# A change to a kernel

A Trainium2 kernel in Tile for eight cores. Each change is traced through the code before it is run; then its result is given, and at the end why.

## The inputs

From the reference program:

~~~python
D_MODEL = 1024
BATCH = 1
SEQ = 2048
DEPTH = 1
N_MIXERS = 2
EPS = 1e-6
ATT_Q_HEADS = 16
ATT_KV_HEADS = 4
ATT_GROUP = ATT_Q_HEADS // ATT_KV_HEADS
ATT_HEAD_DIM = 64
WINDOW = 128
ATT_BLOCK = 128
REL_BUCKETS = 32
REL_MAX_DIST = 128
RET_HEADS = 4
RET_QK_DIM = D_MODEL // RET_HEADS
RET_V_DIM = 2 * RET_QK_DIM
RET_CHUNK = 128
ROPE_BASE = 10000.0
FFN_HIDDEN = -(-8 * D_MODEL // (3 * 256)) * 256
kernel_name = 'hybrid_swa_sink_retention_encoder'
_drawn_inputs = setup_float32
def setup_float32(seed: int = 0) -> dict:
    key = jax.random.key(0)
    ks = jax.random.split(key, 20)
    D = D_MODEL
    n_att = (DEPTH + N_MIXERS - 1) // N_MIXERS
    n_ret = DEPTH // N_MIXERS
    f32 = jnp.float32
    def w(k, shape, fan_in, scale=1.0):
        return jax.random.normal(k, shape, f32) * (scale * fan_in ** -0.5)
    att_qkv_w = (ATT_Q_HEADS + 2 * ATT_KV_HEADS) * ATT_HEAD_DIM
    ret_in_w = 2 * RET_HEADS * RET_QK_DIM + 2 * RET_HEADS * RET_V_DIM
    gam = 1.0 - np.exp(np.linspace(math.log(1 / 32), math.log(1 / 512), RET_HEADS))
    base_logit = jnp.asarray(np.log(gam / (1.0 - gam)), f32)
    return {
        'x': jax.random.normal(ks[0], (BATCH, SEQ, D), f32),
        'c': jax.random.normal(ks[1], (BATCH, D), f32),
        'rel_bias': jax.random.normal(ks[2], (REL_BUCKETS, ATT_Q_HEADS), f32) * 0.5,
        'att_w_qkv': w(ks[3], (n_att, D, att_qkv_w), D),
        'att_w_o': w(ks[4], (n_att, ATT_Q_HEADS * ATT_HEAD_DIM, D), ATT_Q_HEADS * ATT_HEAD_DIM),
        'att_sink': jax.random.normal(ks[5], (n_att, ATT_Q_HEADS), f32),
        'ret_w_in': w(ks[6], (n_ret, D, ret_in_w), D),
        'ret_w_o': w(ks[7], (n_ret, RET_HEADS * RET_V_DIM, D), RET_HEADS * RET_V_DIM),
        'ret_decay_fwd': base_logit[None] + 0.1 * jax.random.normal(ks[8], (n_ret, RET_HEADS), f32),
        'ret_decay_bwd': base_logit[None] + 0.1 * jax.random.normal(ks[9], (n_ret, RET_HEADS), f32),
        'ada_w': w(ks[10], (DEPTH, D, 6 * D), D, 0.5),
        'ada_b': 0.02 * jax.random.normal(ks[11], (DEPTH, 6 * D), f32),
        'mix_norm_pre': 1.0 + 0.05 * jax.random.normal(ks[12], (DEPTH, D), f32),
        'mix_norm_post': 1.0 + 0.05 * jax.random.normal(ks[13], (DEPTH, D), f32),
        'ffn_norm_pre': 1.0 + 0.05 * jax.random.normal(ks[14], (DEPTH, D), f32),
        'ffn_norm_post': 1.0 + 0.05 * jax.random.normal(ks[15], (DEPTH, D), f32),
        'ffn_w_in': w(ks[16], (DEPTH, D, 2 * FFN_HIDDEN), D),
        'ffn_w_out': w(ks[17], (DEPTH, FFN_HIDDEN, D), FFN_HIDDEN),
    }
def setup_float32(seed=0):
    import zlib
    import numpy as np
    out = dict(_drawn_inputs(seed))
    spreads = {}
    factors = {'att_sink': 8.0,
     'mix_norm_pre': 4.959,
     'mix_norm_post': 3.444,
     'ffn_norm_pre': 3.089,
     'ffn_norm_post': 4.093}
    for name, (base, spread) in spreads.items():
        noise = np.random.default_rng([zlib.crc32(name.encode()), seed]).standard_normal(out[name].shape)
        drawn = base * np.exp(spread * noise) if base else spread * noise
        out[name] = __import__('jax').numpy.asarray(drawn.astype(out[name].dtype))
    for name, factor in factors.items():
        out[name] = (out[name] * factor).astype(out[name].dtype)
    return out
def setup_inputs():
    return {k: jnp.asarray(v).astype(jnp.bfloat16) for k, v in setup_float32(0).items()}
~~~

## The kernel

This version passes the check below. Lines that stand in the diff are not repeated here, as marked.

~~~python
# ... lines 1 to 4 stand in the diff
from concourse.libnrt import (
    PhysicalAddress,
    get_dma_mask_from_physical,
    logical_to_physical_core_id,
)
from concourse.libnrt import TRN2_NUM_CORES_PER_NODE as NODE
F32 = mybir.dt.float32
BF16 = mybir.dt.bfloat16
F16 = mybir.dt.float16
ALU = mybir.AluOpType
ACTF = mybir.ActivationFunctionType
GROUPS = [list(range(8))]
NEG = -1e30
def input_shard_spec():
    return {}
def _to_root(arm):
# ... lines 21 to 27 stand in the diff
    for r in range(512):
        rel = r - 255
        n = abs(rel)
        nb, max_exact = 16, 8
        nf = np.float32(max(n, 1))
        large = max_exact + int(
            np.float32(np.log(nf / np.float32(max_exact))) / np.float32(math.log(128 / max_exact)) * np.float32(nb - max_exact)
        )
        large = min(large, nb - 1)
        t[(nb if rel > 0 else 0) + (n if n < max_exact else large), r] = 1.0
        if n > 128:
            t[32, r] = NEG
    return t
def kernel(tc, ins, outs):
    nc = tc.nc
    x = ins["x"][0]
    out = outs[0][0]
    wqkv = ins["att_w_qkv"][0]
    wo = ins["att_w_o"][0]
# ... lines 47 to 60 stand in the diff
        act = es.enter_context(tc.sbuf_pool(name="act", bufs=1))
        work = es.enter_context(tc.sbuf_pool(name="work", bufs=2))
        dram = es.enter_context(tc.tile_pool(name="dram", bufs=1, space=bass.MemoryType.DRAM))
# ... lines 64 to 87 stand in the diff
        )
# ... lines 89 to 225 stand in the diff
        a1 = const.tile([128, 8], F32, name="a1")
        nc.vector.tensor_copy(sh1[:].rearrange("p (r h) -> p r h", h=2), t1[:, :, 0:4].rearrange("p h r -> p r h"))
        nc.vector.scalar_tensor_tensor(
            a1[:].rearrange("p (r h) -> p r h", h=2),
            t1[:, :, 4:8].rearrange("p h r -> p r h"),
            1.0,
            ncol[:, 0:8].rearrange("p (r h) -> p r h", h=2),
            ALU.add,
# ... lines 234 to 243 stand in the diff
                nc.tensor.matmul(
                    ps[:], wkv_v[:, k, pr * 128 : (pr + 1) * 128], hT[:, k, :], start=k == 0, stop=k == 7
                )
            nc.scalar.copy(kT[:, pr, :], ps[:])
        for t2_ in range(2):
            ps = psG.tile([128, 2, 256], F32, name="psv", tag="g")
            for u in range(2):
                t = t2_ * 2 + u
                for k in range(8):
                    nc.tensor.matmul(
                        ps[:, u, :],
                        hT[:, k, t * 128 : (t + 1) * 128],
                        wkv_v[:, k, 256:512],
                        start=k == 0,
# ... lines 258 to 263 stand in the diff
                g = g2 * 2 + u
                for k in range(8):
                    w = wqp[k // 4][:].rearrange("p (k a g n) -> p k a g n", k=4, a=2, g=4)
                    nc.tensor.matmul(
# ... lines 268 to 317 stand in the diff
            ssum = work.tile([128, 16], F32, name="ssum")
            an = b2k("an")[:].rearrange("p (h d) -> p h d", h=16)
            order = [(pr, g, hf) for pr in range(2) for g in range(4) for hf in range(2)]
            ps, ptss, pvs = {}, {}, {}
            def scores(i):
                pr, g, hf = order[i]
                h = (pr * 2 + hf) * 4 + g
                s = psS.tile([128, 384], F32, name="s", tag="s")
                nc.tensor.matmul(
                    s[:],
                    qT[hf * 64 : hf * 64 + 64, pr, g, b * 128 : (b + 1) * 128],
                    kT[hf * 64 : hf * 64 + 64, pr, b * 128 : b * 128 + 384],
                    start=True,
                    stop=True,
                )
                nl = work.tile([128, 384], F32, name="nl", tag="f2k", bufs=3)
                nc.vector.tensor_tensor_reduce(
                    nl[:].rearrange("p (j k) -> p j k", j=3),
                    s[:].rearrange("p (j k) -> p j k", j=3),
                    bias[:, 2 * b : 2 * b + 3, :, h],
                    -0.125,
                    nsink[:, h : h + 1],
                    ALU.add,
# ... lines 341 to 347 stand in the diff
                ps[i] = p
            def turn(i):
                p = ps.pop(i)
                pt = psT.tile([128, 3, 128], BF16, name="pt", tag="t")
                for j in range(3):
                    nc.tensor.transpose(pt[:, j, :], p[:, j * 128 : (j + 1) * 128], ident[:])
                pts = work.tile([128, 3, 128], BF16, name="pts", bufs=3)
                if i % 2 == 0:
                    nc.vector.tensor_copy(pts[:], pt[:])
                else:
                    nc.scalar.copy(pts[:], pt[:])
                ptss[i] = pts
            def weigh(i):
                pr, g, hf = order[i]
                kv = pr * 2 + hf
                if i % 8 == 0:
                    pvs[pr] = psG.tile([128, 8, 64], F32, name="pv", tag="g")
                pts = ptss.pop(i)
                for j in range(3):
                    nc.tensor.matmul(
                        pvs[pr][:, hf * 4 + g, :],
                        pts[:, j, :],
                        vv[:, b + j, kv * 64 : (kv + 1) * 64],
                        start=j == 0,
                        stop=j == 2,
                    )
                if i % 8 == 7:
                    hs = slice(pr * 8, pr * 8 + 8)
                    es_ = work.tile([128, 8], F32, name="es")
                    nc.vector.tensor_tensor(es_[:], nmax[:, hs], nsink[:, hs], ALU.subtract)
                    nc.scalar.activation(es_[:], es_[:], ACTF.Exp)
                    nc.vector.tensor_tensor(es_[:], es_[:], ssum[:, hs], ALU.add)
                    rin = work.tile([128, 8], F32, name="rin")
                    nc.vector.reciprocal(rin[:], es_[:])
# ... lines 382 to 431 stand in the diff
            yield
            tp = psT.tile([128, 8, 128], F16, name="tp", tag="t")
            for k in range(8):
                nc.tensor.transpose(tp[:, k, :], xn[:, k * 128 : (k + 1) * 128], ident16[:])
            h2T[b] = act.tile([128, 8, 128], BF16, name=f"h2T{b}", tag=f"ah{b}")
            for k in range(8):
                dst = h2T[b][:, k, :]
                if k % 2 == 0:
                    nc.vector.tensor_scalar(dst, tp[:, k, :], a2[:, k : k + 1], sh2[:, k : k + 1], ALU.mult, ALU.add)
                else:
# ... lines 442 to 447 stand in the diff
                v = wit[f][:].rearrange("p (k s n) -> p k s n", k=8, s=2)
                ps = psG.tile([128, 4, 128], F32, name="psf", tag="g")
                for m in range(4):
                    for k in range(8):
                        nc.tensor.matmul(
                            ps[:, m, :],
                            v[:, k, m // 2, (m % 2) * 128 : (m % 2) * 128 + 128],
                            h2T[b][:, k, :],
                            start=k == 0,
                            stop=k == 7,
                        )
                t = work.tile([128, 2, 128], F32, name="tanh", bufs=2)
                nc.scalar.activation(t[:], ps[:, 0:2, :], ACTF.Tanh, scale=0.5)
                u = work.tile([128, 2, 128], F32, name="u", bufs=2)
                nc.vector.scalar_tensor_tensor(u[:], t[:], 1.0, ps[:, 0:2, :], ALU.add, ALU.mult)
                nc.vector.scalar_tensor_tensor(
                    gT[b][:, 2 * f : 2 * f + 2, :], u[:], 0.5, ps[:, 2:4, :], ALU.mult, ALU.mult
                )
# ... lines 466 to 499 stand in the diff
                        )
# ... lines 501 to 512 stand in the diff
                next(gen, None)
        def finish(gen):
# ... lines 515 to 540 stand in the diff
~~~

## The check

Each version is built for the chip and then run in the instruction-level simulator with its race detector on. The run must end, and the outputs must be finite and agree with the reference within bounds. A version can fail by a data race, a semaphore race, a deadlock, NaN or inf, wrong values, a read of memory that it has not written, or a refusal by the build. The simulator fills memory that was never written with NaN and refuses most reads of bytes that still belong to an earlier tile. Tile gives a tile its slot at its first write; tiles of one tag take their slots in the order in which the code first writes them, while other ready work may be reordered; a deadlock over slots is found when the kernel is built.

## Change 1, to the kernel above

~~~diff
--- before.py
+++ after.py
@@ -1,4 +1,6 @@
 import math
+from contextlib import ExitStack
+import ml_dtypes
 import numpy as np
 import concourse.bass as bass
 from concourse import mybir
@@ -21,7 +23,8 @@
     me = arm.logical % 8
     phys = [logical_to_physical_core_id(arm.logical - me + r, arm.node_id_4, trn_type="TRN2") for r in range(8)]
     masks = [get_dma_mask_from_physical(p, phys[0]) for p in phys]
-    total = sum(bin(m).count("1") for m in masks[1:])
+    n = [bin(m).count("1") for m in masks]
+    total = [n[1], n[2] + n[3], n[4] + n[5], n[6] + n[7]]
     return me, total, PhysicalAddress.from_phys(phys[0]), masks[me]
 def _bucket_table():
     t = np.zeros((33, 512), np.float32)
@@ -47,14 +50,13 @@
     adaw = ins["ada_w"][0]
     win = ins["ffn_w_in"][0]
     wout = ins["ffn_w_out"][0]
-    onehot_d = nc.inline_tensor(_bucket_table(), name="bucket_onehot")
+    onehot_d = nc.inline_tensor(_bucket_table().astype(ml_dtypes.bfloat16), name="bucket_onehot")
     edge = np.zeros((8, 2), np.float32)
     edge[0, 0] = 8 * NEG
     edge[7, 1] = 8 * NEG
     edge_d = nc.inline_tensor(edge, name="edge_mask")
     ident_d = nc.inline_tensor(np.eye(128, dtype=np.float32), name="ident128")
     pid = nc.partition_id()
-    from contextlib import ExitStack
     with ExitStack() as es:
         const = es.enter_context(tc.sbuf_pool(name="const", bufs=1))
         wpool = es.enter_context(tc.sbuf_pool(name="wts", bufs=12))
@@ -64,24 +66,34 @@
         psS = es.enter_context(tc.psum_pool(name="psS", bufs=2))
         psT = es.enter_context(tc.psum_pool(name="psT", bufs=2))
         psG = es.enter_context(tc.psum_pool(name="psG", bufs=4))
+        es.enter_context(
+            tc.manual_schedule(
+                engines={
+                    mybir.EngineType.PE,
+                    mybir.EngineType.DVE,
+                    mybir.EngineType.Activation,
+                    mybir.EngineType.Pool,
+                    mybir.EngineType.SP,
+                }
+            )
+        )
         def b2k(name, dt=BF16):
             return work.tile([128, 1024], dt, name=name, tag="b2k", bufs=8)
         def wtile(name):
             return wpool.tile([128, 4096], BF16, name=name, tag="w")
         c_sb = const.tile([128, 8], BF16, name="c_sb")
         nc.sync.dma_start(out=c_sb[:], in_=ins["c"][0].rearrange("(p j) -> p j", j=8))
-        aw1_t = wtile("aw1")
-        aw1 = aw1_t[:, 0:2048].rearrange("p (j n) -> p j n", j=8)
+        aw1 = wtile("aw1")[:, 0:2048].rearrange("p (j n) -> p j n", j=8)
         nc.sync.dma_start(
             out=aw1, in_=adaw[:, bass.ds(pid * 256, 256)].rearrange("(p j) n -> p j n", j=8)
         )
+        ident_f = const.tile([128, 128], F32, name="ident_f")
+        nc.scalar.dma_start(out=ident_f[:], in_=ident_d[:, :])
         rb = const.tile([33, 16], BF16, name="rb")
         nc.vector.memset(rb[32:33, :], 1.0)
         nc.scalar.dma_start(out=rb[0:32, :], in_=ins["rel_bias"][:, :])
-        oh_f = work.tile([33, 512], F32, name="oh_f", tag="f2k", bufs=3)
-        nc.scalar.dma_start(out=oh_f[:], in_=onehot_d[:, :])
-        ident_f = const.tile([128, 128], F32, name="ident_f")
-        nc.scalar.dma_start(out=ident_f[:], in_=ident_d[:, :])
+        oh = const.tile([33, 512], BF16, name="oh")
+        nc.scalar.dma_start(out=oh[:], in_=onehot_d[:, :])
         xs = act.tile([128, 2, 1024], BF16, name="xs")
         nc.sync.dma_start(
             out=xs[:], in_=x[bass.ds(pid * 256, 256), :].rearrange("(t p) d -> p t d", p=128)
@@ -89,137 +101,129 @@
         xl, xr = b2k("xl"), b2k("xr")
         nc.sync.dma_start(out=xl[:], in_=x[bass.ds(((pid + 7) % 8) * 256 + 128, 128), :])
         nc.sync.dma_start(out=xr[:], in_=x[bass.ds(((pid + 1) % 8) * 256, 128), :])
+        xslot = [xl[:], xs[:, 1, :], xs[:, 0, :], xr[:]]
         wkv = wtile("wkv")
         wkv_v = wkv[:].rearrange("p (k n) -> p k n", k=8)
         nc.sync.dma_start(
             out=wkv_v[:, :, 0:256], in_=wqkv[:, 1024:1280].rearrange("(k p) n -> p k n", p=128)
         )
-        xslot = [xl[:], xs[:, 1, :], xs[:, 0, :], xr[:]]
         nrow = const.tile([16, 128], BF16, name="nrow")
         nc.scalar.dma_start(out=nrow[0:8, :], in_=ins["mix_norm_pre"][0].rearrange("(k p) -> k p", p=128))
         nc.scalar.dma_start(out=nrow[8:16, :], in_=ins["ffn_norm_pre"][0].rearrange("(k p) -> k p", p=128))
         ab1 = const.tile([8, 256], BF16, name="ab1")
         nc.scalar.dma_start(out=ab1[:], in_=ins["ada_b"][0][0:2048].rearrange("(r n) -> r n", r=8))
-        edge_sb = const.tile([128, 2], F32, name="edge_sb")
-        nc.gpsimd.dma_start(
-            out=edge_sb[:], in_=edge_d[bass.ds(pid, 1), :].rearrange("o n -> (o n)").partition_broadcast(128)
-        )
-        sink_b = const.tile([128, 16], BF16, name="sink_b")
-        nc.gpsimd.dma_start(out=sink_b[:], in_=ins["att_sink"][0].partition_broadcast(128))
-        ident = const.tile([128, 128], BF16, name="ident")
-        nc.vector.tensor_copy(ident[:], ident_f[:])
-        ident16 = const.tile([128, 128], F16, name="ident16")
-        nc.vector.tensor_copy(ident16[:], ident_f[:])
-        flip = const.tile([128, 128], BF16, name="flip")
-        nc.vector.tensor_copy(flip[:], ident_f[:, ::-1])
-        th = const.tile([128, 8], F32, name="th")
-        nc.scalar.activation(th[:], c_sb[:], ACTF.Tanh, scale=0.5)
-        cu = const.tile([128, 8], F32, name="cu")
-        nc.vector.scalar_tensor_tensor(cu[:], th[:], 1.0, c_sb[:], ALU.add, ALU.mult)
-        cact = const.tile([128, 8], F16, name="cact")
-        nc.vector.tensor_scalar(cact[:], cu[:], 0.5, None, ALU.mult)
-        mhalf = const.tile([128, 1], F32, name="mhalf")
+        ab2 = const.tile([8, 512], BF16, name="ab2")
+        nr = const.tile([8, 512], BF16, name="nr")
+        nc.vector.memset(nr[:], 1.0)
+        mhalf = const.tile([128, 2], F32, name="mhalf")
         nc.vector.memset(mhalf[:], -0.5)
-        def rstd_of(ssq, name):
-            r = work.tile([128, 1], F32, name=name, tag="rstd", bufs=8)
-            v = work.tile([128, 1], F32, name=name + "v", tag="rstd", bufs=8)
-            nc.vector.tensor_scalar(v[:], ssq, 1024 * 1e-6, None, ALU.add)
-            nc.gpsimd.tensor_tensor(r[:], v[:], mhalf[:], ALU.pow)
-            return r
-        m1p = psG.tile([128, 512], F32, name="m1p", tag="g")
-        for j in range(8):
-            nc.tensor.matmul(m1p[0:1, 0:256], cact[:, j : j + 1], aw1[:, j, :], start=j == 0, stop=j == 7)
         m1s = const.tile([1, 256], F32, name="m1s")
-        sent1 = nc.vector.tensor_copy(m1s[:], m1p[0:1, 0:256])
-        oh = const.tile([33, 512], BF16, name="oh")
-        nc.vector.tensor_copy(oh[:], oh_f[:])
-        bvp = psG.tile([128, 4, 16], F32, name="bvp", tag="g")
-        for j in range(4):
-            nc.tensor.matmul(bvp[:, j, :], oh[:, j * 128 : (j + 1) * 128], rb[:], start=True, stop=True)
-        bvs = const.tile([128, 4, 16], BF16, name="bvs")
-        nc.vector.tensor_scalar(bvs[:], bvp[:], 8.0, None, ALU.mult)
-        bvd = dram.tile([512, 16], BF16, name="bvd")
-        nc.scalar.dma_start(out=bvd[:].rearrange("(j p) h -> p j h", p=128), in_=bvs[:])
         m1 = const.tile([8, 256], F32, name="m1")
         with tc.collective(replica_groups=GROUPS, shared_outs=[m1[:]], sems=1) as cc:
+            edge_sb = const.tile([128, 2], F32, name="edge_sb")
+            nc.gpsimd.dma_start(
+                out=edge_sb[:], in_=edge_d[bass.ds(pid, 1), :].rearrange("o n -> (o n)").partition_broadcast(128)
+            )
+            sink_b = const.tile([128, 16], BF16, name="sink_b")
+            nc.gpsimd.dma_start(out=sink_b[:], in_=ins["att_sink"][0].partition_broadcast(128))
+            th = const.tile([128, 8], F32, name="th")
+            nc.scalar.activation(th[:], c_sb[:], ACTF.Tanh, scale=0.5)
+            cu = const.tile([128, 8], F32, name="cu")
+            nc.vector.scalar_tensor_tensor(cu[:], th[:], 1.0, c_sb[:], ALU.add, ALU.mult)
+            cact = const.tile([128, 8], F16, name="cact")
+            nc.vector.tensor_scalar(cact[:], cu[:], 0.5, None, ALU.mult)
+            ident16 = const.tile([128, 128], F16, name="ident16")
+            m1p = psG.tile([128, 512], F32, name="m1p", tag="g")
+            for j in range(8):
+                nc.tensor.matmul(m1p[0:1, 0:256], cact[:, j : j + 1], aw1[:, j, :], start=j == 0, stop=j == 7)
+            m1s_copy = nc.vector.tensor_copy(m1s[:], m1p[0:1, 0:256])
             (recv,) = cc.sems
             inc = cc.remote_dma_broadcast_einops(m1[:], m1s[:], remote_sem=recv, repeat="R p f -> S (R p) f")
             cc.wait_inc(recv, inc, acquire=[m1[:]])
-        def load(out_, in_, eng=None, gate=False):
-            d = (eng or nc.sync).dma_start(out=out_, in_=in_)
-            if gate:
-                tc.add_manual_dep(d.ins, sent1.ins.name, mybir.DependencyInfo(mybir.DependencyClass.Sync, mybir.DependencyReason.DATA))
-            return d
-        load(wkv_v[:, :, 256:512], wqkv[:, 1280:1536].rearrange("(k p) n -> p k n", p=128), gate=True)
-        wq = []
+        sync_dep = mybir.DependencyInfo(mybir.DependencyClass.Sync, mybir.DependencyReason.DATA)
+        bulk = []
+        def load(out_, in_, mb):
+            d = nc.sync.dma_start(out=out_, in_=in_)
+            if not bulk:
+                tc.add_manual_dep(d.ins, m1s_copy.ins.name, sync_dep)
+            depth = 0.0
+            for prev, size in reversed(bulk):
+                depth += size
+                if depth >= 2.0:
+                    tc.add_manual_dep(d.ins, prev.ins.name, sync_dep)
+                    break
+            bulk.append((d, mb))
+        load(wkv_v[:, :, 256:512], wqkv[:, 1280:1536].rearrange("(k p) n -> p k n", p=128), 0.5)
+        wq, wqp = [], []
         for i in range(2):
             t = wtile(f"wq{i}")
             load(
                 t[:].rearrange("p (k n) -> p k n", k=4),
                 wqkv[i * 512 : (i + 1) * 512, 0:1024].rearrange("(k p) n -> p k n", p=128),
+                1.0,
             )
             wq.append(t)
-        bias = act.tile([128, 5, 128, 16], BF16, name="bias")
-        for i, j0 in ((3, 0), (1, 256), (2, 128)):
-            load(bias[:, i, :, :], bass.AP(bvd[:].tensor, bvd[:].offset + j0 * 16, [[16, 128], [1, 2048]]).rearrange("p (k h) -> p k h", h=16))
-        wqp = []
         for i in range(2):
-            t = wtile(f"wqp{i}")
-            dv = t[:].rearrange("p (k a g h d) -> p (k a) g h d", k=4, a=2, h=2, g=4)
-            sv = wq[i][:].rearrange("p (k a h g d) -> p (k a) h g d", k=4, a=2, h=2, g=4)
-            for h in range(2):
-                nc.vector.tensor_copy(dv[:, :, :, h, :], sv[:, :, h, :, :])
-            wqp.append(t)
-        aw2 = wtile("aw2")[:].rearrange("p (j n) -> p j n", j=8)
-        load(aw2, adaw[:, bass.ds(pid * 512 + 2048, 512)].rearrange("(p j) n -> p j n", j=8))
-        ab2 = const.tile([8, 512], BF16, name="ab2")
-        load(ab2[:], ins["ada_b"][0][2048:6144].rearrange("(r n) -> r n", r=8))
-        wot = []
-        for i in range(2):
-            t = wtile(f"wo{i}")
-            load(
-                t[:].rearrange("p (k n) -> p k n", k=4),
-                wo[i * 512 : (i + 1) * 512, :].rearrange("(k p) n -> p k n", p=128),
-            )
-            wot.append(t)
-        wit = []
-        for f in range(11):
-            t = wtile(f"wi{f}")
-            v = t[:].rearrange("p (k s n) -> p k s n", k=8, s=2)
-            for s in range(2):
-                c0 = s * 2816 + f * 256
-                load(v[:, :, s, :], win[:, c0 : c0 + 256].rearrange("(k p) n -> p k n", p=128))
-            wit.append(t)
-        wut = []
-        for i in range(6):
-            n = 4 if i < 5 else 2
-            t = wtile(f"wu{i}")
-            load(
-                t[:, : n * 1024].rearrange("p (k n) -> p k n", k=n),
-                wout[i * 512 : i * 512 + n * 128, :].rearrange("(k p) n -> p k n", p=128),
-            )
-            wut.append(t)
+            wqp.append(wtile(f"wqp{i}"))
+        def rstd_of(ssq, name, n=1):
+            r = work.tile([128, n], F32, name=name, tag="rstd", bufs=8)
+            v = work.tile([128, n], F32, name=name + "v", tag="rstd", bufs=8)
+            nc.vector.tensor_scalar(v[:], ssq, 1024 * 1e-6, None, ALU.add)
+            nc.gpsimd.tensor_tensor(r[:], v[:], mhalf[:, 0:n], ALU.pow)
+            return r
         hT = act.tile([128, 8, 512], F16, name="hT", tag="hg0")
-        for t in (2, 1, 0, 3):
-            ssq = work.tile([128, 1], F32, name="ssq", bufs=8)
+        ident = const.tile([128, 128], BF16, name="ident")
+        flip = const.tile([128, 128], BF16, name="flip")
+        ncol = const.tile([128, 16], F32, name="ncol")
+        bvs = const.tile([128, 4, 16], BF16, name="bvs")
+        bvd = dram.tile([512, 16], BF16, name="bvd")
+        def stats(t, u, ssq):
             junk = b2k("junk")
-            nc.scalar.activation(junk[:], xslot[t], ACTF.Square, accum_out=ssq[:])
-            r = rstd_of(ssq[:], "rx")
+            if u == 0:
+                nc.scalar.activation(junk[:], xslot[t], ACTF.Square, accum_out=ssq[:, u : u + 1])
+            else:
+                nc.vector.tensor_tensor_reduce(
+                    junk[:], xslot[t], xslot[t], 1.0, 0.0, ALU.mult, ALU.add, ssq[:, u : u + 1]
+                )
+        def turn_x(t, u, r):
             xn = b2k("xn", F16)
-            nc.vector.tensor_scalar(xn[:], xslot[t], r[:], 32.0, ALU.mult, ALU.mult)
+            nc.vector.tensor_scalar(xn[:], xslot[t], r[:, u : u + 1], 32.0, ALU.mult, ALU.mult)
             tp = psT.tile([128, 8, 128], F16, name="tp", tag="t")
             for k in range(8):
                 nc.tensor.transpose(tp[:, k, :], xn[:, k * 128 : (k + 1) * 128], ident16[:])
-            if t % 2:
+            return tp
+        def keep_x(t, u, tp):
+            if u == 0:
+                nc.scalar.copy(hT[:, :, t * 128 : (t + 1) * 128], tp[:])
+            else:
                 nc.vector.tensor_copy(hT[:, :, t * 128 : (t + 1) * 128], tp[:])
-            else:
-                nc.scalar.copy(hT[:, :, t * 128 : (t + 1) * 128], tp[:])
-        nps = psT.tile([128, 16], BF16, name="nps", tag="t")
+        ssq = work.tile([128, 2], F32, name="ssq", bufs=8)
+        stats(2, 0, ssq)
+        stats(1, 1, ssq)
+        r = rstd_of(ssq[:], "rx", 2)
+        nc.vector.tensor_copy(ident16[:], ident_f[:])
+        tp = [turn_x(2, 0, r), turn_x(1, 1, r)]
+        ssq = work.tile([128, 2], F32, name="ssq", bufs=8)
+        stats(0, 0, ssq)
+        keep_x(2, 0, tp[0])
+        stats(3, 1, ssq)
+        rh = rstd_of(ssq[:], "rx", 2)
+        keep_x(1, 1, tp[1])
+        bvp = psG.tile([128, 4, 16], F32, name="bvp", tag="g")
+        for j in range(4):
+            nc.tensor.matmul(bvp[:, j, :], oh[:, j * 128 : (j + 1) * 128], rb[:], start=True, stop=True)
+        nc.vector.tensor_scalar(bvs[:], bvp[:], 8.0, None, ALU.mult)
+        nc.gpsimd.dma_start(out=bvd[:].rearrange("(j p) h -> p j h", p=128), in_=bvs[:])
+        nc.vector.tensor_copy(ident[:], ident_f[:])
+        nc.vector.tensor_copy(flip[:], ident_f[:, ::-1])
+        nps = psG.tile([128, 16], BF16, name="nps", tag="g")
         nc.tensor.transpose(nps[:], nrow[:], ident[0:16, 0:16])
-        ncol = const.tile([128, 16], F32, name="ncol")
+        tp = [turn_x(0, 0, rh), turn_x(3, 1, rh)]
         nc.vector.tensor_copy(ncol[:], nps[:])
+        keep_x(0, 0, tp[0])
+        keep_x(3, 1, tp[1])
         nc.vector.tensor_tensor(m1[:], m1[:], ab1[:], ALU.add)
-        t1 = psT.tile([128, 2, 8], F32, name="t1", tag="t")
+        t1 = psG.tile([128, 2, 8], F32, name="t1", tag="g")
         for h in range(2):
             nc.tensor.transpose(t1[:, h, :], m1[:, h * 128 : (h + 1) * 128], ident_f[0:8, 0:8])
         sh1 = const.tile([128, 8], F32, name="sh1")
@@ -234,10 +238,59 @@
             ALU.mult,
         )
         for k in range(8):
-            nc.vector.tensor_scalar(hT[:, k, :], hT[:, k, :], a1[:, k : k + 1], sh1[:, k : k + 1], ALU.mult, ALU.add)
+            if k in (1, 4, 7):
+                nc.scalar.activation(
+                    hT[:, k, :], hT[:, k, :], ACTF.Identity, bias=sh1[:, k : k + 1], scale=a1[:, k : k + 1]
+                )
+            else:
+                nc.vector.tensor_scalar(
+                    hT[:, k, :], hT[:, k, :], a1[:, k : k + 1], sh1[:, k : k + 1], ALU.mult, ALU.add
+                )
+        aw2 = wtile("aw2")[:].rearrange("p (j n) -> p j n", j=8)
+        load(aw2, adaw[:, bass.ds(pid * 512 + 2048, 512)].rearrange("(p j) n -> p j n", j=8), 1.0)
+        nc.sync.dma_start(out=ab2[:], in_=ins["ada_b"][0][2048:6144].rearrange("(r n) -> r n", r=8))
+        nc.sync.dma_start(out=nr[0:2, :], in_=ins["mix_norm_post"][0].rearrange("(r n) -> r n", r=2))
+        nc.sync.dma_start(out=nr[6:8, :], in_=ins["ffn_norm_post"][0].rearrange("(r n) -> r n", r=2))
+        bias = act.tile([128, 5, 128, 16], BF16, name="bias")
+        for i, j0 in ((3, 0), (1, 256), (2, 128)):
+            toep = bass.AP(bvd[:].tensor, bvd[:].offset + j0 * 16, [[16, 128], [1, 2048]])
+            load(bias[:, i, :, :], toep.rearrange("p (k h) -> p k h", h=16), 0.5)
+        wot = []
+        for i in range(2):
+            t = wtile(f"wo{i}")
+            load(
+                t[:].rearrange("p (k n) -> p k n", k=4),
+                wo[i * 512 : (i + 1) * 512, :].rearrange("(k p) n -> p k n", p=128),
+                1.0,
+            )
+            wot.append(t)
+        wit = []
+        for f in range(11):
+            t = wtile(f"wi{f}")
+            v = t[:].rearrange("p (k s n) -> p k s n", k=8, s=2)
+            for s in range(2):
+                c0 = s * 2816 + f * 256
+                load(v[:, :, s, :], win[:, c0 : c0 + 256].rearrange("(k p) n -> p k n", p=128), 0.5)
+            wit.append(t)
+        wut = []
+        for i in range(6):
+            n = 4 if i < 5 else 2
+            t = wtile(f"wu{i}")
+            load(
+                t[:, : n * 1024].rearrange("p (k n) -> p k n", k=n),
+                wout[i * 512 : i * 512 + n * 128, :].rearrange("(k p) n -> p k n", p=128),
+                1.0,
+            )
+            wut.append(t)
         kT = act.tile([128, 2, 512], F16, name="kT")
         vv = act.tile([128, 4, 256], BF16, name="vv")
         qT = act.tile([128, 2, 4, 256], F16, name="qT")
+        def permute_wq(i):
+            dv = wqp[i][:].rearrange("p (k a g h d) -> p (k a) g h d", k=4, a=2, h=2, g=4)
+            sv = wq[i][:].rearrange("p (k a h g d) -> p (k a) h g d", k=4, a=2, h=2, g=4)
+            for h in range(2):
+                nc.vector.tensor_copy(dv[:, :, :, h, :], sv[:, :, h, :, :])
+        permute_wq(0)
         for pr in range(2):
             ps = psG.tile([128, 512], F32, name="psk", tag="g")
             for k in range(8):
@@ -258,6 +311,7 @@
                         stop=k == 7,
                     )
             nc.vector.tensor_copy(vv[:, t2_ * 2 : t2_ * 2 + 2, :], ps[:])
+        permute_wq(1)
         def q_proj(pr, g2):
             ps = psG.tile([128, 2, 256], F32, name="psq", tag="g")
             for u in range(2):
@@ -268,50 +322,49 @@
                         ps[:, u, :], w[:, k % 4, pr, g, :], hT[:, k, 128:384], start=k == 0, stop=k == 7
                     )
             nc.vector.tensor_copy(qT[:, pr, g2 * 2 : g2 * 2 + 2, :], ps[:, :, ::-1])
+        nsink = const.tile([128, 16], F32, name="nsink")
+        nc.vector.tensor_scalar(nsink[:], sink_b[:], -1.0, None, ALU.mult)
         q_proj(0, 0)
+        nc.vector.tensor_scalar(bias[:, 0, :, :], bias[:, 3, :, :], edge_sb[:, 0:1], None, ALU.add)
         q_proj(0, 1)
-        m2p = psG.tile([128, 512], F32, name="m2p", tag="g")
-        for j in range(8):
-            nc.tensor.matmul(m2p[0:1, :], cact[:, j : j + 1], aw2[:, j, :], start=j == 0, stop=j == 7)
         m2s = const.tile([1, 512], F32, name="m2s")
-        nc.vector.tensor_copy(m2s[:], m2p[0:1, :])
         m2 = const.tile([8, 512], F32, name="m2")
-        with tc.collective(replica_groups=GROUPS, shared_outs=[m2[:]], sems=1) as cc:
-            (recv,) = cc.sems
-            inc = cc.remote_dma_broadcast_einops(m2[:], m2s[:], remote_sem=recv, repeat="R p f -> S (R p) f")
-            cc.wait_inc(recv, inc, acquire=[m2[:]])
-        nc.vector.tensor_tensor(m2[:], m2[:], ab2[:], ALU.add)
         md = dram.tile([8, 512], F32, name="md")
-        nc.scalar.dma_start(out=md[:], in_=m2[:])
-        t2 = psT.tile([128, 4, 8], F32, name="t2", tag="t")
-        for q in range(4):
-            nc.tensor.transpose(t2[:, q, :], m2[:, q * 128 : (q + 1) * 128], ident_f[0:8, 0:8])
         sh2 = const.tile([128, 8], F32, name="sh2")
         a2 = const.tile([128, 8], F32, name="a2")
-        nc.vector.tensor_copy(sh2[:].rearrange("p (r q) -> p r q", q=4), t2[:, :, 2:4].rearrange("p q r -> p r q"))
-        nc.vector.scalar_tensor_tensor(
-            a2[:].rearrange("p (r q) -> p r q", q=4),
-            t2[:, :, 4:6].rearrange("p q r -> p r q"),
-            1.0,
-            ncol[:, 8:16].rearrange("p (r q) -> p r q", q=4),
-            ALU.add,
-            ALU.mult,
-        )
-        G = []
-        for i, (r0, nm) in enumerate(((0, "mix_norm_post"), (6, "ffn_norm_post"))):
-            g = act.tile([128, 1024], F32, name=f"G{i}")
-            nc.gpsimd.dma_start(
-                out=g[:], in_=md[r0 : r0 + 2, :].rearrange("r n -> (r n)").partition_broadcast(128)
+        G = [act.tile([128, 1024], F32, name=f"G{i}") for i in range(2)]
+        def ada2_send():
+            m2p = psG.tile([128, 512], F32, name="m2p", tag="g")
+            for j in range(8):
+                nc.tensor.matmul(m2p[0:1, :], cact[:, j : j + 1], aw2[:, j, :], start=j == 0, stop=j == 7)
+            nc.scalar.copy(m2s[:], m2p[0:1, :])
+            with tc.collective(replica_groups=GROUPS, shared_outs=[m2[:]], sems=1) as cc:
+                (recv,) = cc.sems
+                inc = cc.remote_dma_broadcast_einops(m2[:], m2s[:], remote_sem=recv, repeat="R p f -> S (R p) f")
+                cc.wait_inc(recv, inc, acquire=[m2[:]])
+        def ada2_use():
+            nc.vector.tensor_tensor(m2[:], m2[:], ab2[:], ALU.add)
+            gm = work.tile([8, 512], F32, name="gm", tag="f2k", bufs=3)
+            nc.vector.scalar_tensor_tensor(gm[:], m2[:], 32.0, nr[:], ALU.mult, ALU.mult)
+            nc.gpsimd.dma_start(out=md[:], in_=gm[:])
+            for i, r0 in ((0, 0), (1, 6)):
+                nc.gpsimd.dma_start(
+                    out=G[i][:], in_=md[r0 : r0 + 2, :].rearrange("r n -> (r n)").partition_broadcast(128)
+                )
+            t2 = psG.tile([128, 4, 8], F32, name="t2", tag="g")
+            for q in range(4):
+                nc.tensor.transpose(t2[:, q, :], m2[:, q * 128 : (q + 1) * 128], ident_f[0:8, 0:8])
+            nc.vector.tensor_copy(
+                sh2[:].rearrange("p (r q) -> p r q", q=4), t2[:, :, 2:4].rearrange("p q r -> p r q")
             )
-            npb = b2k("npb")
-            nc.gpsimd.dma_start(out=npb[:], in_=ins[nm][0].partition_broadcast(128))
-            nc.gpsimd.tensor_tensor(g[:], g[:], npb[:], ALU.mult)
-            nc.gpsimd.tensor_scalar(g[:], g[:], 32.0, None, ALU.mult)
-            G.append(g)
-        nc.vector.tensor_scalar(bias[:, 0, :, :], bias[:, 3, :, :], edge_sb[:, 0:1], None, ALU.add)
-        nc.vector.tensor_scalar(bias[:, 4, :, :], bias[:, 1, :, :], edge_sb[:, 1:2], None, ALU.add)
-        nsink = const.tile([128, 16], F32, name="nsink")
-        nc.vector.tensor_scalar(nsink[:], sink_b[:], -1.0, None, ALU.mult)
+            nc.vector.scalar_tensor_tensor(
+                a2[:].rearrange("p (r q) -> p r q", q=4),
+                t2[:, :, 4:6].rearrange("p q r -> p r q"),
+                1.0,
+                ncol[:, 8:16].rearrange("p (r q) -> p r q", q=4),
+                ALU.add,
+                ALU.mult,
+            )
         aT = [act.tile([128, 8, 128], BF16, name=f"aT{b}", tag=f"ah{b}") for b in range(2)]
         def attention(b):
             nmax = work.tile([128, 16], F32, name="nmax")
@@ -341,7 +394,7 @@
                     ALU.min,
                     nmax[:, h : h + 1],
                 )
-                p = work.tile([128, 384], BF16, name="p", bufs=3)
+                p = work.tile([128, 384], BF16, name="p", bufs=4)
                 nc.scalar.activation(
                     p[:], nl[:], ACTF.Exp, bias=nmax[:, h : h + 1], scale=-1.0, accum_out=ssum[:, h : h + 1]
                 )
@@ -382,50 +435,53 @@
                     nc.vector.tensor_tensor(
                         an[:, hs, :], pvs[pr][:], rin[:].unsqueeze(2).to_broadcast([128, 8, 64]), ALU.mult
                     )
-            for i in range(16 + 4):
+            for i in range(16 + 5):
+                if 0 <= i - 3 < 16:
+                    turn(i - 3)
+                if 0 <= i - 4 < 16:
+                    weigh(i - 4)
                 if i < 16:
                     scores(i)
-                if 0 <= i - 2 < 16:
-                    turn(i - 2)
-                if 0 <= i - 3 < 16:
-                    weigh(i - 3)
-                if i == 19:
+                if i == 20:
                     at = psT.tile([128, 8, 128], BF16, name="at", tag="t")
                     for k in range(8):
                         nc.tensor.transpose(
                             at[:, k, :], an[:, 2 * k : 2 * k + 2, :].rearrange("p a d -> p (a d)"), flip[:]
                         )
-                    nc.scalar.copy(aT[b][:], at[:])
+                    nc.vector.tensor_copy(aT[b][:, 0:4, :], at[:, 0:4, :])
+                    nc.scalar.copy(aT[b][:, 4:8, :], at[:, 4:8, :])
                 yield
-        def ssq_psum(ps2, name):
-            sq = work.tile([128, 2], F32, name="sq", bufs=4)
-            for i in range(2):
-                junk = b2k("junk")
-                nc.scalar.activation(junk[:, 0:512], ps2[i][:], ACTF.Square, accum_out=sq[:, i : i + 1])
+        def ssq_half(sq, ps, i):
+            junk = b2k("junk")
+            nc.scalar.activation(junk[:, 0:512], ps[:], ACTF.Square, accum_out=sq[:, i : i + 1])
+        def rstd_of_halves(sq, name):
             s = work.tile([128, 1], F32, name="sq1", bufs=4)
             nc.vector.tensor_tensor(s[:], sq[:, 0:1], sq[:, 1:2], ALU.add)
             return rstd_of(s[:], name)
         x2 = [act.tile([128, 1024], F32, name=f"x2_{b}") for b in range(2)]
         h2T, gT = [None, None], [None, None]
         def attn_out(b):
-            ps2 = [psG.tile([128, 512], F32, name="pso", tag="g") for _ in range(2)]
-            for k in range(8):
-                for i in range(2):
+            sq = work.tile([128, 2], F32, name="sq", bufs=4)
+            tmp = []
+            for i in range(2):
+                ps = psG.tile([128, 512], F32, name="pso", tag="g")
+                sl = slice(i * 512, (i + 1) * 512)
+                for k in range(8):
                     wv = wot[k // 4][:].rearrange("p (k n) -> p k n", k=4)
-                    nc.tensor.matmul(
-                        ps2[i][:], aT[b][:, k, :], wv[:, k % 4, i * 512 : (i + 1) * 512],
-                        start=k == 0, stop=k == 7,
-                    )
-            r = ssq_psum(ps2, "ro")
+                    nc.tensor.matmul(ps[:], aT[b][:, k, :], wv[:, k % 4, sl], start=k == 0, stop=k == 7)
+                ssq_half(sq, ps, i)
+                nc.vector.tensor_tensor(x2[b][:, sl], ps[:], G[0][:, sl], ALU.mult)
+                yield
+            r = rstd_of_halves(sq, "ro")
             yield
+            sq = work.tile([128, 2], F32, name="sq", bufs=4)
             for i in range(2):
                 sl = slice(i * 512, (i + 1) * 512)
-                nc.vector.scalar_tensor_tensor(x2[b][:, sl], ps2[i][:], r[:], G[0][:, sl], ALU.mult, ALU.mult)
-                nc.vector.tensor_tensor(x2[b][:, sl], x2[b][:, sl], xs[:, b, sl], ALU.add)
-            ssq = work.tile([128, 1], F32, name="ssq", bufs=8)
-            junk = b2k("junk")
-            nc.scalar.activation(junk[:], x2[b][:], ACTF.Square, accum_out=ssq[:])
-            r = rstd_of(ssq[:], "r2")
+                nc.vector.scalar_tensor_tensor(x2[b][:, sl], x2[b][:, sl], r[:], xs[:, b, sl], ALU.mult, ALU.add)
+                junk = b2k("junk")
+                nc.scalar.activation(junk[:, 0:512], x2[b][:, sl], ACTF.Square, accum_out=sq[:, i : i + 1])
+            yield
+            r = rstd_of_halves(sq, "r2")
             yield
             xn = b2k("xn", F16)
             nc.vector.tensor_scalar(xn[:], x2[b][:], r[:], 32.0, ALU.mult, ALU.mult)
@@ -442,6 +498,7 @@
                     nc.scalar.activation(
                         dst, tp[:, k, :], ACTF.Identity, bias=sh2[:, k : k + 1], scale=a2[:, k : k + 1]
                     )
+            yield
         def ffn_in(b):
             gT[b] = act.tile([128, 22, 128], BF16, name=f"gT{b}", tag=f"hg{b}")
             for f in range(11):
@@ -466,34 +523,40 @@
                 yield
         mine = [None, None]
         def ffn_out(b):
-            ps2 = [psG.tile([128, 512], F32, name="psy", tag="g") for _ in range(2)]
-            for k in range(22):
-                for i in range(2):
+            sq = work.tile([128, 2], F32, name="sq", bufs=4)
+            mine[b] = b2k(f"mine{b}")
+            tmp = []
+            for i in range(2):
+                ps = psG.tile([128, 512], F32, name="psy", tag="g")
+                sl = slice(i * 512, (i + 1) * 512)
+                for k in range(22):
                     n = 4 if k < 20 else 2
                     wv = wut[k // 4][:, : n * 1024].rearrange("p (k n) -> p k n", k=n)
-                    nc.tensor.matmul(
-                        ps2[i][:], gT[b][:, k, :], wv[:, k % 4, i * 512 : (i + 1) * 512],
-                        start=k == 0, stop=k == 21,
-                    )
-            r = ssq_psum(ps2, "ry")
-            mine[b] = b2k(f"mine{b}")
+                    nc.tensor.matmul(ps[:], gT[b][:, k, :], wv[:, k % 4, sl], start=k == 0, stop=k == 21)
+                ssq_half(sq, ps, i)
+                t = work.tile([128, 512], F32, name="tmp", tag="f2k", bufs=3)
+                nc.vector.tensor_tensor(t[:], ps[:], G[1][:, sl], ALU.mult)
+                tmp.append(t)
+            r = rstd_of_halves(sq, "ry")
             for i in range(2):
                 sl = slice(i * 512, (i + 1) * 512)
-                tmp = work.tile([128, 512], F32, name="tmp", tag="f2k", bufs=3)
-                nc.vector.scalar_tensor_tensor(tmp[:], ps2[i][:], r[:], G[1][:, sl], ALU.mult, ALU.mult)
-                nc.vector.tensor_tensor(mine[b][:, sl], tmp[:], x2[b][:, sl], ALU.add)
+                nc.vector.scalar_tensor_tensor(mine[b][:, sl], tmp[i][:], r[:], x2[b][:, sl], ALU.mult, ALU.add)
         def gather(b):
             ev = [wtile(f"ev{b}{i}") for i in range(2)]
             rows = out.rearrange("(r t p) d -> t r p d", r=8, t=2)[b]
-            with tc.collective(replica_groups=GROUPS, shared_outs=[e[:] for e in ev], sems=1, alternate_barrier_sems=True) as cc:
-                (recv,) = cc.sems
+            def slot(r, n=1):
+                return ev[r // 4][:, (r % 4) * 1024 : (r % 4 + n) * 1024]
+            with tc.collective(
+                replica_groups=GROUPS, shared_outs=[e[:] for e in ev], sems=4, alternate_barrier_sems=True
+            ) as cc:
+                ffn_out(b)
                 for arm in tc.SwitchCoreId([mybir.EngineType.Pool, mybir.EngineType.SP], n=512):
                     me, total, root, mask = _to_root(arm)
                     if me:
                         cc.remote_dma(
-                            ev[me // 4][:, (me % 4) * 1024 : (me % 4 + 1) * 1024],
+                            slot(me),
                             mine[b][:],
-                            remote_sem=recv,
+                            remote_sem=cc.sems[me // 2],
                             pid=root.pnc,
                             routing_id=root.rid,
                             dma_engine_mask=mask,
@@ -501,12 +564,12 @@
                     else:
                         nc.sync.dma_start(out=rows[0], in_=mine[b][:])
                         cc.wait_entry_barrier(synchronizes=[e[:] for e in ev])
-                        cc.wait_inc(recv, total, acquire=[e[:] for e in ev])
-                        for i in range(2):
-                            lo = 1 - i
+                        for p in range(4):
+                            r0, n = (1, 1) if p == 0 else (2 * p, 2)
+                            cc.wait_inc(cc.sems[p], total[p], acquire=[slot(r0, n)])
                             nc.sync.dma_start(
-                                out=rows[i * 4 + lo : i * 4 + 4].rearrange("r p d -> p r d"),
-                                in_=ev[i][:, lo * 1024 :].rearrange("p (r d) -> p r d", d=1024),
+                                out=rows[r0 : r0 + n].rearrange("r p d -> p r d"),
+                                in_=slot(r0, n).rearrange("p (r d) -> p r d", r=n),
                             )
         def run(gen, n):
             for _ in range(n):
@@ -515,26 +578,33 @@
             for _ in gen:
                 pass
         at0, at1 = attention(0), attention(1)
+        o0, o1 = attn_out(0), attn_out(1)
         f0, f1 = ffn_in(0), ffn_in(1)
-        run(at0, 4)
+        run(at0, 2)
+        ada2_send()
+        run(at0, 2)
         q_proj(1, 0)
+        nc.vector.tensor_scalar(bias[:, 4, :, :], bias[:, 1, :, :], edge_sb[:, 1:2], None, ALU.add)
         run(at0, 4)
         q_proj(1, 1)
-        finish(at0)
+        run(at0, 4)
+        ada2_use()
+        run(at0, 8)
         run(at1, 3)
-        for _ in attn_out(0):
-            run(at1, 2)
-        o1 = attn_out(1)
+        run(at0, 1)
+        run(at1, 2)
+        for _ in range(7):
+            run(o0, 1)
+            run(at1, 1)
+        finish(o0)
         for f in range(11):
             run(f0, 1)
-            if f < 6:
+            if f < 5:
                 run(at1, 2)
             else:
                 finish(at1)
-                run(o1, 1)
+                run(o1, 2 if f == 5 else 1)
         finish(o1)
         finish(f1)
-        ffn_out(0)
         gather(0)
-        ffn_out(1)
         gather(1)
~~~

### Trace

1. Hunks in order.
 - `_to_root`: `total` becomes four sums, one per pair of senders.
 - One-hot table: BF16 in DRAM, loaded straight into `oh`; `oh_f` goes.
 - `tc.manual_schedule` over five engines: each issues in written order.
 - Preamble: `nr`, `ab2` and `mhalf` [128,2] are added; the first collective now encloses the `m1p` work.
 - `load`: a manual dependency keeps about 2 MB in flight. Tag "w" (`wts`, bufs=12) is touched by `aw1`, `wkv`, `wq`, `wqp`, `aw2`, `wo`, `wi`, `wu` and `ev`.
 - x path: `stats`, `turn_x`, `keep_x` in pairs; `nps` and `t1` move from psT to psG.
 - Modulation is split over ACT and DVE.
 - `aw2`, bias, `wo`, `wi` and `wu` loads stand after modulation; `permute_wq` stands after those.
 - `ada2_send`, `ada2_use`: gains go through `gm` and `md`.
 - Attention lags by one more trip, with `p` bufs=4. `attn_out` and `ffn_out` scale one half at a time.
 - `gather`: four semaphores, `ffn_out` inside. The driver is re-interleaved.

2. Semaphores of `gather`. Sender `me` uses `cc.sems[me // 2]`: 1 goes to 0, 2 and 3 to 1, 4 and 5 to 2, 6 and 7 to 3. `total` is `[n[1], n[2] + n[3], n[4] + n[5], n[6] + n[7]]`. For p=0 the wait covers slot 1; for p=1 slots 2 and 3; for p=3 slots 6 and 7, which are `ev[1][:, 2048:4096]`. No range crosses the two tiles. Slot 0 is not read, since `rows[0]` comes from `mine[b]`. Each wait needs every increment its own semaphore can receive, so no partial sum meets it early.

3. First reads of new data. `nr` is set to 1.0 and rows 0:2 and 6:8 are then loaded, so all 8 rows are written before `gm`. `gm = m2 * 32 * nr` gives the gain times the norm in rows 0, 1, 6 and 7; the two broadcasts read exactly `r0`=0 and 6. The old product is the same. `rb` row 32 is memset and rows 0:32 loaded. `ident16` is written on DVE before `turn_x` transposes. `oh` holds 1, 0 and `NEG`, where `NEG` rounds finitely in BF16.

4. Operands. `tensor_tensor_reduce(junk, xslot, xslot, 1.0, 0.0, mult, add, ...)` has the argument order of the call in `scores`, and both inputs start at partition 0. `mhalf[:, 0:n]` matches `v` for n of 1 and 2. Pool's `pow` reads only SBUF. `gm` on DVE reads SBUF tiles at partition 0. GpSimd never names a PSUM tile.

5. Generators. `at0` receives 2+2+4+4+8=20 trips, then one more, reaching i=20. `weigh(15)` runs at i=19, so `an` is complete for the transposes at i=20. `at1` receives 3+2+7=12, then two per trip for f=0..4, passing 21. `o0` has seven yields and is finished before `f0`. `o1` gets 2+5 and is finished. `q_proj(1,0)` and `q_proj(1,1)` both precede `scores(8)`, the first with pr=1. `bias[:, 4]` is written before `at1` starts. `ada2_use` precedes `o0`, which reads `G[0]`.

6. Other pools. psG order at the projections is `psk`, `psk`, `psv`, `psv`, each drained on ACT or DVE. `pts` bufs=3 with `turn(i-3)` and `weigh(i-4)` holds at most two. `gT0` (22·128·2 = 5632 bytes) follows `hT` (8192 bytes) under "hg0"; `hT` is last read by `q_proj(1,1)`, issued earlier.

7. Tag "w", by first write. `wqp.append(wtile(f"wqp{i}"))` writes nothing; the first write of `wqp0` is `nc.vector.tensor_copy(dv[...], sv[...])` in `permute_wq(0)`, after every `wi` and `wu` load in the code. The written order is therefore:
 - 1 `aw1`, 2 `wkv`, 3 `wq0`, 4 `wq1`, 5 `aw2`, 6 `wo0`, 7 `wo1`;
 - 8 to 18 `wi0` to `wi10`;
 - 19 to 24 `wu0` to `wu5`;
 - 25 `wqp0`, 26 `wqp1`.
 In the version before, `wqp` was copied between the `wq` loads and `aw2`, so it stood fifth and sixth.

8. Does the order close on itself? Twelve slots are taken once `wi4` is loaded. `wi5` can follow `aw1`, whose last reader is the `m1p` matmul. `wi6` can follow `wkv`: PE can finish `psk` twice and `psv` twice in the four psG buffers without the later DVE copies. That leaves `wq0`, `wq1`, `aw2`, `wo0`, `wo1` and `wi0` to `wi6` in place.
 `wi7` needs a thirteenth place to be vacated. `wq0` is released by `permute_wq(0)`, which must write `wqp0`; `wq1` by `permute_wq(1)`, later on DVE. `aw2` is read by `ada2_send`, after `q_proj(0, 0)`, which reads `wqp`. `wo` and `wi` are read by `attn_out` and `ffn_in`, later still on PE. Each release stands behind `wqp0`.
 With first writes of a tag taken in code order, `wqp0` stands behind `wi7` through `wu5`. So `wi7` waits for a release that waits for `wqp0`, which waits for `wi7`.

9. Can the pacing in `load` open the ring? `depth >= 2.0` only delays a load until an older one lands; it could let DVE arrive at `permute_wq(0)` while slots are still unused. That would help only if `wqp0` could take a slot ahead of `wi7`. Under first writes in code order it cannot, and the early `wtile` call reserves nothing. `manual_schedule` keeps DVE at `permute_wq(0)`, ahead of the `psv` copies and the `psq` copies, so nothing past it on DVE runs either. What `manual_schedule` does to slot order across engines is not printed; the order used here is the general one. The ring stands.

10. Weighing. Semaphores, values and first reads close in the printed lines. The slot ring of step 8 arises on every schedule that keeps the tag order and would be met while the kernel is built, before any number is formed. The main doubt is whether manual scheduling hands slots out by creation or by arrival, in which case `wqp0` would fit early. The forecast is a deadlock over the "w" slots.

Verdict before the run: it deadlocks (chance of passing: 41 in 100).

### Result

The version deadlocked.

~~~text
concourse.bass_interp.DeadlockException: Deadlock detected!
Tile wi7_325 (needed by I-326, InstDMACopy from kernel.py::146) is waiting for a slot of tag 'w' of pool 'wts' (bufs=12); all of that tag's slots are held by aw2_291, wi0_304, wi1_307, wi2_310, wi3_313, wi4_316, wi5_319, wi6_322, wo0_300, wo1_302, wq0_184, wq1_186.
If the tiles on a line above must be live at the same time, raise bufs= for their tag or give some of them another tag.
Core 0, ins I-327, InstDMACopy from kernel.py::146 deadlocked waiting for instruction I-326, InstDMACopy from kernel.py::146 to start in instruction I-327
Core 0, ins I-329, InstDMACopy from kernel.py::146 deadlocked waiting for instruction I-327, InstDMACopy from kernel.py::146 to start in instruction I-329
Core 0, ins I-333, InstDMACopy from kernel.py::146 deadlocked waiting for instruction I-332, InstDMACopy from kernels/tile
~~~

## Why change 1 failed

Another version passed the same check. Against the failing version:

~~~diff
--- before.py
+++ after.py
@@ -59,7 +59,7 @@
     pid = nc.partition_id()
     with ExitStack() as es:
         const = es.enter_context(tc.sbuf_pool(name="const", bufs=1))
-        wpool = es.enter_context(tc.sbuf_pool(name="wts", bufs=12))
+        wpool = es.enter_context(tc.sbuf_pool(name="wts", bufs=10))
         act = es.enter_context(tc.sbuf_pool(name="act", bufs=1))
         work = es.enter_context(tc.sbuf_pool(name="work", bufs=2))
         dram = es.enter_context(tc.tile_pool(name="dram", bufs=1, space=bass.MemoryType.DRAM))
@@ -164,7 +164,7 @@
             )
             wq.append(t)
         for i in range(2):
-            wqp.append(wtile(f"wqp{i}"))
+            wqp.append(wpool.tile([128, 4096], BF16, name=f"wqp{i}", tag="wp", bufs=2))
         def rstd_of(ssq, name, n=1):
             r = work.tile([128, n], F32, name=name, tag="rstd", bufs=8)
             v = work.tile([128, n], F32, name=name + "v", tag="rstd", bufs=8)
@@ -264,24 +264,6 @@
                 1.0,
             )
             wot.append(t)
-        wit = []
-        for f in range(11):
-            t = wtile(f"wi{f}")
-            v = t[:].rearrange("p (k s n) -> p k s n", k=8, s=2)
-            for s in range(2):
-                c0 = s * 2816 + f * 256
-                load(v[:, :, s, :], win[:, c0 : c0 + 256].rearrange("(k p) n -> p k n", p=128), 0.5)
-            wit.append(t)
-        wut = []
-        for i in range(6):
-            n = 4 if i < 5 else 2
-            t = wtile(f"wu{i}")
-            load(
-                t[:, : n * 1024].rearrange("p (k n) -> p k n", k=n),
-                wout[i * 512 : i * 512 + n * 128, :].rearrange("(k p) n -> p k n", p=128),
-                1.0,
-            )
-            wut.append(t)
         kT = act.tile([128, 2, 512], F16, name="kT")
         vv = act.tile([128, 4, 256], BF16, name="vv")
         qT = act.tile([128, 2, 4, 256], F16, name="qT")
@@ -322,6 +304,24 @@
                         ps[:, u, :], w[:, k % 4, pr, g, :], hT[:, k, 128:384], start=k == 0, stop=k == 7
                     )
             nc.vector.tensor_copy(qT[:, pr, g2 * 2 : g2 * 2 + 2, :], ps[:, :, ::-1])
+        wit = [None] * 11
+        for f in (0, 1, 2, 3, 4, 5, 6, 7, 9, 10, 8):
+            t = wpool.tile([128, 4096], BF16, name=f"wi{f}", tag="wp", bufs=2) if f > 8 else wtile(f"wi{f}")
+            v = t[:].rearrange("p (k s n) -> p k s n", k=8, s=2)
+            for s in range(2):
+                c0 = s * 2816 + f * 256
+                load(v[:, :, s, :], win[:, c0 : c0 + 256].rearrange("(k p) n -> p k n", p=128), 0.5)
+            wit[f] = t
+        wut = []
+        for i in range(6):
+            n = 4 if i < 5 else 2
+            t = wtile(f"wu{i}")
+            load(
+                t[:, : n * 1024].rearrange("p (k n) -> p k n", k=n),
+                wout[i * 512 : i * 512 + n * 128, :].rearrange("(k p) n -> p k n", p=128),
+                1.0,
+            )
+            wut.append(t)
         nsink = const.tile([128, 16], F32, name="nsink")
         nc.vector.tensor_scalar(nsink[:], sink_b[:], -1.0, None, ALU.mult)
         q_proj(0, 0)
~~~

The message says `wi7` waits for a slot of tag `w` while all twelve are held by `aw2`, `wo0`, `wo1`, `wq0`, `wq1` and `wi0` to `wi6`.

Change 1 moved the copies that first write `wqp0` and `wqp1` into `permute_wq`, after every `wi` and `wu` load. `wqp.append(wtile(f"wqp{i}"))` takes no slot, because a slot comes with the first write. By first write, fourteen tiles precede `wi7`: `aw1`, `wkv`, `wq0`, `wq1`, `aw2`, `wo0`, `wo1`, `wi0` to `wi6`. `aw1` and `wkv` gave up theirs, which leaves the twelve named. `wq0` is released only by `permute_wq(0)`, which must write `wqp0`; tiles of one tag are first written in code order, so `wqp0` stands behind `wi7`. The readers of the other eleven come after `wqp0` on DVE or PE. That first-write rule, given with the check, decides the case.

In the passing kernel the same copies stood between the `wq` loads and `aw2`.

The repair takes `wqp` out of tag `w` into `tag="wp", bufs=2`, and drops `wts` to `bufs=10`, still twelve tiles of space. It also writes the `wi` loads after both `permute_wq` calls; `wi9` and `wi10` reuse the `wp` slots. The ring is removed, not hidden.

On a chip. The build stops while the instructions are being ordered, so no program exists and nothing reaches a chip.

The trace in hindsight. The forecast was right, by the true cause. Steps 7 and 8 decided it: `wqp0` placed 25th by first write, and the twelve holders listed in step 8 are exactly those of the message.

Recounted: seven tiles up to `wo1`, eleven `wi`, six `wu`, then `wqp0` and `wqp1`, 26 in all before `ev`; `at1` gets 3+2+7=12 trips and then ten more, over its 21. 

Step 9 rested on an unprinted point, how `manual_schedule` hands out slots. The result settles it: the early `wtile` call reserved nothing, and the pacing in `load` did not let `wqp0` in. The semaphore count of step 2 and the generator count of step 5 stand in lines the repair leaves alone, in a version that passed.

To carry over. When a change moves the first write of a pooled tile past other loads of its tag, list that tag's tiles by first write and check, for each tile that finds all slots held, that some holder's release does not depend on that tile or on one further down the list.
